# A change to a kernel

A Trainium2 kernel in raw Bass. Each change is traced through the code before it is run; then its result is given, and at the end why.

## The inputs

From the reference program:

~~~python
D_MODEL = 1024
BATCH = 1
SEQ = 256
DEPTH = 1
CHUNK = 64
EPS = 1e-6
N_BRANCH = 2
CONV_DIM = D_MODEL
CONV_WIDTH = 3
SSM_EXPAND = 2
D_SSM = SSM_EXPAND * D_MODEL
SSM_HEAD_DIM = 64
SSM_HEADS = D_SSM // SSM_HEAD_DIM
SSM_GROUPS = 8
SSM_STATE = 128
SSM_CONV_WIDTH = 4
SSM_CONV_DIM = D_SSM + 2 * SSM_GROUPS * SSM_STATE
DT_MIN = 1e-3
DT_MAX = 1e-1
D_FF = 4 * D_MODEL
N_MOD = 6
HEAD_DIM = 64
FOX_HEADS = 8
DIFF_HEADS = 4
FOX_WIDTH = FOX_HEADS * HEAD_DIM
DIFF_WIDTH = DIFF_HEADS * 2 * HEAD_DIM
MIX_WIDTH = FOX_WIDTH + DIFF_WIDTH
IN_WIDTH = 3 * FOX_WIDTH + FOX_HEADS + 3 * DIFF_WIDTH
D_FF_2 = ((8 * D_MODEL // 3 + 255) // 256) * 256
BLOCK_Q = 128
_drawn_inputs = setup_inputs
def setup_inputs(seed=0):
    out = dict(first_inputs(seed))
    for name, value in second_inputs(seed + 1).items():
        if name != "x":
            out[name + "_2"] = value
    return out
def setup_inputs(seed=0):
    import zlib
    import numpy as np
    out = dict(_drawn_inputs(seed))
    spreads = {}
    factors = {'ssm_conv_b': 8.0,
     'd_skip': 7.037,
     'ssm_norm_w': 3.275,
     'ln1_g_2': 8.0,
     'ln2_g_2': 8.0,
     'b_f_2': 8.0,
     'fox_qk_g_2': 8.0,
     'diff_qk_g_2': 8.0,
     'diff_lam_2': 3.197,
     'diff_norm_g_2': 26.428}
    for name, (base, spread) in spreads.items():
        noise = np.random.default_rng([zlib.crc32(name.encode()), seed]).standard_normal(out[name].shape)
        drawn = base * np.exp(spread * noise) if base else spread * noise
        out[name] = __import__('jax').numpy.asarray(drawn.astype(out[name].dtype))
    for name, factor in factors.items():
        out[name] = (out[name] * factor).astype(out[name].dtype)
    return out
~~~

## The kernel

This version passes the check below. Parts that the changes do not touch are left out, as marked.

~~~python
from contextlib import ExitStack
import numpy as np
import concourse.bass as bass
from concourse import mybir
F32 = mybir.dt.float32
F32R = mybir.dt.float32r
I32 = mybir.dt.int32
ALU = mybir.AluOpType
ACT = mybir.ActivationFunctionType
AX_X = mybir.AxisListType.X
P = 128
T = 256
TT = T // P
D = 1024
KB = D // P
CW = 256
NB = CW // P
DSSM = 2 * D
HEADS = 32
GROUPS = 8
HD = 64
DFF1 = 4 * D
DFF2 = 2816
EPS = 1e-6
NEG = -1.0e30
LAM_INIT = 0.2
NRAW, NHL, NACC, NF = 3, 3, 3, 4
NA0 = 2 * D // CW
U1, YC, YS, MG, U2, HID, U3, MX, U4, HID2 = 0, 8, 16, 32, 40, 48, 80, 88, 96, 104
class Step:
    def __init__(self, kind, j, part, kts, cols, act, kt0=0, k=0, nk=1):
        self.kind, self.j, self.part, self.kts, self.cols = kind, j, part, kts, cols
        self.act, self.kt0, self.k, self.nk = act, kt0, k, nk
        self.tokens_out = kind in ("dt", "fv", "dv", "fg")
        self.last = k == nk - 1
        self.g = None
        self.full = kts * cols == KB * CW
        self.tile = None
def plan():
    steps = []
    def add(kind, j, w, r0, rows, c0, cols, act, kt0=0, k=0, nk=1):
        steps.append(Step(kind, j, (w, r0, rows, c0, cols), rows // P, cols, act, kt0, k, nk))
    w_in = "w_in"
    GL, CB, CC, CX, Z, XBC = 0, 2 * D, 3 * D, 4 * D, 5 * D, 5 * D + DSSM
    DT = XBC + DSSM + 2 * GROUPS * P
# ... lines 46 to 94 left out
def tile_rows(w, part, kts):
    name, r0, rows, c0, cols = part
    return w[name][0][r0:r0 + rows, c0:c0 + cols].reshape(kts, P, cols).transpose(1, 0, 2).reshape(P, kts * cols)
N_VEC = 3 * HEADS + 8 + 4 * HD
# ... lines 99 to 120 left out
def build(nc, a, out):
    steps = plan()
    NS = len(steps)
    first = {}
    for n, s in enumerate(steps):
        first.setdefault((s.kind, s.j, s.k), n)
    start_of = {}
    for n, s in enumerate(steps):
        start_of.setdefault(s.kind, n)
    QK_ORDER = [(s.kind, s.j) for s in steps if s.kind in ("dq", "dk", "fq", "fk")]
    X0, C0, Z0, I0 = (start_of[k] for k in ("xbc", "cc", "z", "dq"))
    SCAN0 = C0 + 1
    NCOL = 12 * KB - NB * NA0
    XCOL = 2 * KB
    ACOL = NCOL - KB
    col_step = [1 + m if m < XCOL else SCAN0 + 17 + m - XCOL if m < ACOL else start_of["o2"] + 2 + m - ACOL
                for m in range(NCOL)]
    col_at = {n: m for m, n in enumerate(col_step)}
    MOD1_AT, MOD2_AT, MOD3_AT, MOD4_AT = (col_step[c - NB * NA0 - 1] + 3 for c in (48, 64, 88, 96))
    tick_at = {(I0 + slot // NB, slot % NB): m
               for m, slot in enumerate((6, 7, 9, 10, 14, 15, 16, 18, 20, 21, 22, 23, 24, 25))}
    LO_NB = 1
    last_ticks = range(len(tick_at), 21)
    stream = [("ada", n) for n in range(NA0)] + [("step", 0), ("step", 1)]
    for n in range(2, NS):
        stream.append(("step", n))
        if n - 4 in col_at:
            stream.append(("col", col_at[n - 4]))
    raw_stream = [item for item in stream if item[0] != "col"]
    raw_at = {item: r for r, item in enumerate(raw_stream)}
    with ExitStack() as ctx, ExitStack() as programs:
        def sb(name, shape, dt=F32, stack=ctx):
            return stack.enter_context(nc.sbuf_tensor(name, shape, dt))
        sems = {}
        class Sems:
            def __call__(self, name):
                if name not in sems:
                    sems[name] = ctx.enter_context(nc.semaphore(name))
                return sems[name]
        S = Sems()
# ... lines 161 to 181 left out
        stg = sb("stg", [P, 2, T + 3])
        cv = sb("cv", [P, 2, T])
        cct = sb("cct", [P, 2, T])
        gt = sb("gt", [P, 2, T])
# ... lines 186 to 189 left out
        DIAG = [diag_a[:, 0, :], diag_a[:, 1, :], diag_b[:, 0, :], diag_b[:, 1, :]]
# ... lines 191 to 200 left out
        EX = [ex[:, 0, :], ex[:, 1, :]] + [t_[:, :, :].rearrange("p a b -> p (a b)")[:, 0:3 * P] for t_ in (gt, cct)]
# ... lines 202 to 237 left out
        acc = [ctx.enter_context(nc.psum_tensor(f"acc{i}", [P, 512], F32)) for i in range(NACC)]
        M0, M1, M2, M3, M4 = (ctx.enter_context(nc.psum_tensor(f"m{i}", [P, 512], F32)) for i in range(5))
# ... lines 240 to 242 left out
        ssm_w = par[:, 2, :]
        SH = [mod[:, 0:8], mod[:, 24:32], None, mod[:, 48:56], mod[:, 72:80]]
        SCL = [mod[:, 8:16], mod[:, 32:40], None, mod[:, 56:64], mod[:, 80:88]]
        GATE = [mod[:, 16:24], mod[:, 40:48], mod[:, 64:72], mod[:, 88:96]]
        LN = [ln_cols[:, 0:8], ln_cols[:, 8:16], None, ln2_cols[:, 0:8], ln2_cols[:, 8:16]]
        NORM_U = [U1, U2, None, U3, U4]
        NEG_LAM = small[:, 0:1]
        def dest(i):
            for base, hi, lo, n0 in ((HID2, hidh, hidl, 0), (U4, uh, ul, 0), (MX, mxh, mxl, None), (U3, uh, ul, 0),
                                     (HID, hidh, hidl, 0), (U2, uh, ul, 0), (MG, ych, ycl, 0), (YS, ysh, ysl, 0),
                                     (YC, ych, ycl, 0), (U1, uh, ul, 0)):
                if i >= base:
                    b = i - base
                    if n0 is None:
                        b = (b + 4) % 8
                    return hi[:, b, :], lo[:, b, :]
        def operands(base):
            return {U1: (uh, ul), YC: (ych, ycl), YS: (ysh, ysl), MG: (ych, ycl), U2: (uh, ul), HID: (hidh, hidl),
                    U3: (uh, ul), MX: (mxh, mxl), U4: (uh, ul), HID2: (hidh, hidl)}[base]
        def raw_of(item, s=None):
            slot = raw_at[item] % NRAW
            return raw[:, slot, 0:s.kts, 0:s.cols] if s else raw[:, slot, :, :]
        def ada_of(n):
            return raw_of(("ada", n)).rearrange("p k c -> p (k c)").rearrange("p (b k) -> p b k", k=D)
        def wait_raw(eng, item):
            r = raw_at[item]
            eng.wait_ge(S(f"raw_in{r % NRAW}"), 16 * (r // NRAW + 1))
        N_CONST = 20
        def drained(s, nb):
            i = NB * s.j + nb
            if s.kind in ("dq", "dk", "fq", "fk"):
                return "qk_raw", NB * QK_ORDER.index((s.kind, s.j)) + nb + 1
            return {
                "dt": ("dt_z", nb + 1), "fg": ("fg_z", nb + 1), "xbc": ("cv_init", i + 1), "cc": ("cc_out", i + 1),
                "cx": ("cx_in", i + 1), "cb": ("f_ready", YC + i + 1), "gc": ("gate", i + 1), "gs": ("gate", 9 + i),
                "co": ("gate_used", i + 1), "so": ("gate_used", 9 + i), "z": ("sz_done", i + 1),
                "wo": ("x_ready", i + 1), "dn": ("x_ready", KB + i + 1), "o2": ("x_ready", 3 * KB + i + 1),
                "d2": ("x_ready", 4 * KB + i + 1), "up": ("relu", i + 1), "gt": ("silu_g", i + 1),
                "u2": ("f_ready", HID2 + i + 1), "dv": ("v_out", i + 1), "fv": ("v_out", 5 + i),
            }[s.kind]
        def product_with(w):
            return w // 2 if w < 8 else w - 4
        def product_of(w):
            return product_with(w) if 0 <= w < 16 and (w >= 8 or w % 2) else None
        def split_late(n):
            return I0 <= n < start_of["o2"]
        def z_blocks(zs):
            return range(NB * (zs - 5), NB * (zs - 4)) if 5 <= zs < 9 else range(8, 16) if zs == 9 else ()
        unfinished = [0]
        for s_ in steps:
            unfinished.append(unfinished[-1] + (not s_.last))
        def wait_step(eng, n):
            if steps[n].last:
                eng.wait_ge(S("acc_ready"), steps[n].g + NB)
            else:
                eng.wait_ge(S("part_done"), unfinished[n + 1])
        block = programs.enter_context(nc.Block())
        @block.sync
        def _(sp):
            sp.dma_start(cact[:, 0, :], a["c_rows"][0:1, :].to_broadcast([P, D])).then_inc(S("c_in"), 16)
            sp.dma_start(par_all[:, :], a["params"]).then_inc(S("par_in"), 16)
            for item in stream:
                kind, n = item
                if kind == "col":
                    if n == 0:
                        sp.wait_ge(S("pc"), N_CONST)
                    elif n == XCOL:
                        sp.wait_ge(S("y_done"), HEADS)
                    elif n == ACOL:
                        sp.wait_ge(S("pv_done"), 12)
                    if n >= 2:
                        sp.wait_ge(S("col_sum"), n - 1)
                    sp.dma_start(colw[:, n % 2, :], a["ada_cols"][n]).then_inc(S(f"col_in{n % 2}"), 16)
                    continue
                r = raw_at[item]
                if r >= NRAW:
                    before, b = raw_stream[r - NRAW]
                    if before == "step":
                        sp.wait_ge(S("lo_ready"), b + 1)
                    else:
                        sp.wait_ge(S("ada_sum"), b + 1)
                if kind == "step":
# ... lines 325 to 335 left out
            for b in range(KB):
                sp.wait_ge(S("x_ready"), 4 * KB + b + 1)
                sp.dma_start(out[:, b * T:(b + 1) * T], xT[:, b, :]).then_inc(S("out_done"), 16)
            sp.wait_ge(S("out_done"), 16 * KB)
        @block.gpsimd
        def _(pool):
            pool.memset(ident[:, :], 0.0).then_inc(S("pc"), 1)
            pool.memset(ones[:, :], 1.0).then_inc(S("pc"), 1)
            pool.memset(blk64[:, :], 0.0).then_inc(S("pc"), 1)
            pool.memset(tri[:, :], 1.0).then_inc(S("pc"), 1)
            pool.memset(min_st[:, :], 0.0).then_inc(S("pc"), 1)
            pool.memset(mask_ts[:, :], 0.0).then_inc(S("pc"), 1)
            pool.memset(eps[:, :], EPS).then_inc(S("pc"), 1)
            pool.memset(stg[:, :, 0:3], 0.0).then_inc(S("pc"), 1)
            distf = ex[:, 0, :]
            disti = ex[:, 1, :].bitcast(I32)
            pool.iota(disti[:, 0:P], pattern=[[1, P]], base=0, channel_multiplier=-1).then_inc(S("pc"), 1)
            pool.iota(disti[:, P:3 * P], pattern=[[1, T]], base=-P, channel_multiplier=-1).then_inc(S("pc"), 1)
            pool.wait_ge(S("pc"), 10)
            pool.affine_select(out=ident[:, :], in_=ident[:, :], compare_op=ALU.not_equal, fill=1.0, base=0,
                               pattern=[[-1, P]], channel_multiplier=1).then_inc(S("pc"), 1)
            for i, o in enumerate((0, HD)):
                pool.wait_ge(S("pc"), 11 + i)
                pool.memset(blk64[o:o + HD, o:o + HD], 1.0).then_inc(S("pc"), 1)
            pool.wait_ge(S("pc"), 13)
            pool.affine_select(out=tri[:, :], in_=tri[:, :], compare_op=ALU.is_ge, fill=0.0, base=0,
                               pattern=[[1, T]], channel_multiplier=-1).then_inc(S("pc"), 1)
            pool.affine_select(out=min_st[:, :], in_=min_st[:, :], compare_op=ALU.is_ge, fill=NEG, base=0,
                               pattern=[[1, T]], channel_multiplier=-1).then_inc(S("pc"), 1)
            pool.tensor_copy(distf, disti).then_inc(S("pc"), 1)
            pool.wait_ge(S("pc"), 16)
            for dst, src in ((mask_ts, mask_ts[:, :]), (dist_ts, distf)):
                pool.affine_select(out=dst[:, 0:P], in_=src[:, 0:P], compare_op=ALU.is_ge, fill=NEG, base=0,
                                   pattern=[[-1, P]], channel_multiplier=1).then_inc(S("pc"), 1)
                pool.affine_select(out=dst[:, P:3 * P], in_=src[:, P:3 * P], compare_op=ALU.is_ge, fill=NEG, base=P,
                                   pattern=[[-1, T]], channel_multiplier=1).then_inc(S("pc"), 1)
            def lo_part(i):
                hi, lo = dest(i)
                pool.wait_ge(S("act_hi"), i + 1)
                pool.tensor_tensor(lo, fr[:, i % NF, :], hi.bitcast(F32), ALU.subtract).then_inc(S("act_lo"), 1)
# ... lines 376 to 393 left out
            for n in range(NS):
# ... lines 395 to 407 left out
                if 0 <= zs < 8:
                    for nb in range(NB):
                        b = NB * zs + nb
                        pool.wait_ge(S("sz_done"), b + 1)
                        pool.wait_ge(S("yadd_done"), b + 1)
                        pool.tensor_tensor(xs[:, b, :], xs[:, b, :], gt[:, nb, :], ALU.mult).then_inc(S("yz_done"), 1)
                for b in z_blocks(zs):
                    lo_part(YS + b)
# ... lines 416 to 437 left out
        def _(act):
            def split_hi(n):
                s = steps[n]
                wait_raw(act, ("step", n))
                if n >= NHL:
                    wait_step(act, n - NHL)
                act.activation(w_hi[:, n % NHL, 0:s.kts, 0:s.cols], raw_of(("step", n), s), ACT.Copy)\
                   .then_inc(S("hi_ready"), 1)
            def hi_part(i, shift=None):
                hi, _ = dest(i)
                x = fr[:, i % NF, :]
                act.wait_ge(S("f_ready"), i + 1)
                if shift is None:
                    act.activation(hi, x, ACT.Copy).then_inc(S("act_hi"), 1)
                else:
                    act.activation(hi, x, ACT.Identity, bias=shift)
                    act.activation(x, x, ACT.Identity, bias=shift).then_inc(S("act_hi"), 1)
            def x_square(i):
                if i < KB:
                    act.wait_ge(S("x_in"), 16)
                else:
                    act.wait_ge(S("x_ready"), i + 1 - KB)
                if i >= 4:
                    act.wait_ge(S("xsum_done"), i - 3)
                act.activation(sq[:, i % 4, :], xT[:, i % KB, :], ACT.Square).then_inc(S("xsq"), 1)
            def log_exp_table():
                act.preload_act_table_set("natural_log_exp_and_others")
            def inverse_root(dst, sums, n, done):
                link(act.activation(dst, sums, ACT.Ln, bias=eps[:, :], scale=1.0 / n))
                act.activation(dst, dst, ACT.Exp, scale=-0.5).then_inc(S(done), 1)
            def x_root(n):
                log_exp_table()
                act.wait_ge(S("xsum_done"), KB * (n + 1))
                inverse_root(rt[:, 0, :], M4[:, 0:T], D, "xroot")
            def x_norm(n):
                if n:
                    x_root(n)
                if NORM_U[n] is not None:
                    for b in range(KB):
                        hi_part(NORM_U[n] + b, SH[n][:, b:b + 1] if b % 2 == 0 else None)
            chain = [0]
            def link(ins):
                chain[0] += 1
                ins.then_inc(S("act_chain"), 1)
                act.wait_ge(S("act_chain"), chain[0])
            def log1p_exp_parts(w, z, k):
                act.wait_ge(S(("dt_z", "fg_z")[k]), NB)
                link(act.activation(w[:, 0, :], z, ACT.Abs))
                act.activation(w[:, 1, :], w[:, 0, :], ACT.Exp, scale=-1.0).then_inc(S("sp_e"), 1)
                act.wait_ge(S("sp_w"), k + 1)
                act.activation(w[:, 3, :], w[:, 2, :], ACT.Ln).then_inc(S("sp_ln"), 1)
            act.wait_ge(S("pc"), N_CONST)
            act.wait_ge(S("par_in"), 16)
            act.wait_ge(S("c_in"), 16)
# ... lines 492 to 502 left out
            def attn_tick(m):
                if m < 16:
                    b, e = m % 2, EX[m % 4]
                    act.wait_ge(S("mx_done"), m + 1)
                    if m == 0:
                        act.wait_ge(S("col_sum"), ACOL)
                    if m >= 4:
                        act.wait_ge(S("tr_done"), product_with(m - 4) + 1)
# ... lines 511 to 515 left out
                if c is not None:
                    act.wait_ge(S("tr_done"), c + 1)
                    if c >= 2:
                        act.wait_ge(S("pv_done"), c - 1)
                    act.activation(sc[:, c % 2, :], M3[:, 0:3 * P], ACT.Copy).then_inc(S("pt_done"), 1)
                c = product_of(m - 4)
                if c is not None and c < 4:
                    act.wait_ge(S("o_copied"), c + 1)
                    act.activation(sq[:, 0, :], cv[:, c % 2, :], ACT.Square).then_inc(S("osq"), 1)
                c = product_of(m - 5)
                if c is not None and c < 4:
                    act.wait_ge(S("osum"), c + 1)
                    if c:
                        act.wait_ge(S("f_ready"), MX + c)
                    inverse_root(sq[:, 1, :], M0[:, 0:T], P, "oroot")
                if c is not None and c >= 4 and c % 2:
# ... lines 532 to 537 left out
            for n in range(NS):
# ... lines 539 to 555 left out
                for nb in range(NB):
                    bank = acc[(s.g + nb) % NACC]
                    ps, free = bank[:, 0:T], S(drained(s, nb)[0])
                    takes = s.last and s.kind in ("xbc", "cc", "gc", "z", "gs", "up", "dq", "dk", "fq", "fk", "fv",
                                                  "dv", "gt")
                    if takes:
                        act.wait_ge(S("acc_ready"), s.g + nb + 1)
                    elif pending:
                        hi_part(pending.pop())
                    if s.kind == "xbc":
                        i = NB * s.j + nb
                        fb = (i + 16) % 32
                        if i >= 2:
                            act.wait_ge(S("conv_done"), i - 1)
                            act.wait_ge(S("silu_done"), i - 1)
                        if i == 1:
                            act.wait_ge(S("c2_in"), 16)
                            act.activation(cact[:, 1, :], cact[:, 1, :], ACT.Silu).then_inc(S("cact"), 1)
                        act.activation(stg[:, i % 2, 3:T + 3], ps, ACT.Copy).then_inc(S("stg_ready"), 1)
                        act.activation(cv[:, i % 2, :], ps, ACT.Identity, bias=ssm_b[:, fb:fb + 1],
                                       scale=ssm_w[:, 96 + fb:97 + fb]).then_inc(free, 1)
                    if s.kind == "cc":
                        if s.j:
                            act.wait_ge(S("cx_in"), NB * (s.j - 1) + nb + 1)
                        act.activation(cct[:, nb, :], ps, ACT.Copy).then_inc(free, 1)
                    if s.kind in ("gc", "gs"):
                        c = (4 * (s.kind == "gs") + s.j) * NB + nb
                        if c >= NB:
                            act.wait_ge(S("gate_used"), c - NB + 1)
                        if c >= 8:
                            act.wait_ge(S("yz_done"), 16)
                        act.activation(gt[:, nb, :], ps, ACT.Sigmoid).then_inc(free, 1)
                    if s.kind == "z":
                        i = NB * s.j + nb
                        if i >= 2:
                            act.wait_ge(S("yz_done"), i - 1)
                        else:
                            act.wait_ge(S("gate_used"), 8)
                        act.activation(gt[:, nb, :], ps, ACT.Silu).then_inc(free, 1)
                    if s.kind == "up":
                        i = NB * s.j + nb
                        if i >= 2:
                            act.wait_ge(S("f_ready"), HID + i - 1)
                        act.activation(gt[:, nb, :], ps, ACT.Relu).then_inc(free, 1)
                    if s.kind == "gt":
                        i = NB * s.j + nb
                        if i >= 2:
                            act.wait_ge(S("f_ready"), HID2 + i - 1)
                        act.activation(gt[:, nb, :], ps, ACT.Silu).then_inc(free, 1)
                    if s.kind in ("dq", "dk", "fq", "fk"):
                        b = {"dq": 0, "dk": 4, "fq": 8, "fk": 12}[s.kind] + NB * s.j + nb
                        if nb == 0 and QK_ORDER.index((s.kind, s.j)):
                            act.wait_ge(S("qsum_done"), QK_ORDER.index((s.kind, s.j)))
                        act.activation(sq[:, 2 + nb, :], ps, ACT.Square).then_inc(S("qsq"), 1)
                        act.activation(qk[:, b, :], ps, ACT.Copy).then_inc(free, 1)
                    if s.kind in ("fv", "dv"):
                        o = (4 * (s.kind == "dv")) * P + s.j * CW
                        act.activation(v[:, nb, o:o + CW], ps, ACT.Copy).then_inc(free, 1)
                    prev = steps[n - 1].kind if n else ""
                    if nb == 0 and prev in ("dq", "dk", "fq", "fk"):
                        jq += 1
                        act.wait_ge(S("qsum_done"), jq)
                        if jq > 1:
                            act.wait_ge(S("qbc_done"), jq - 1)
                        act.activation(qs[:, :], M0[:, 0:8], ACT.Copy).then_inc(S("qsum_read"), 1)
                        act.wait_ge(S("qsum_read"), jq)
                        inverse_root(qr[:, :], qs[:, :], HD, "qroot")
                    if X0 <= n and NB * (n - X0) + nb - 1 in range(32):
                        i = NB * (n - X0) + nb - 1
                        fb = (i + 16) % 32
                        dst = xs[:, fb, :] if fb < 16 else bct[:, fb - 16, :]
                        act.wait_ge(S("conv_done"), i + 1)
                        act.activation(dst, cv[:, i % 2, :], ACT.Silu).then_inc(S("silu_done"), 1)
                    if takes and pending:
                        hi_part(pending.pop())
                    base = {"cb": YC, "so": MG, "up": HID, "u2": HID2}.get(s.kind)
                    if base is not None and s.last:
                        pending.append(base + NB * s.j + nb)
                    for kind, norm in (("wo", 1), ("dn", 2), ("o2", 4)):
                        if s.kind == kind and s.last:
                            x_square(KB * norm + NB * s.j + nb)
                    q = NB * (n - SCAN0) + nb
                    if 0 <= q < HEADS:
                        if q % 4 == 0:
                            g = q // 4
                            act.wait_ge(S("scores"), g + 1)
                            if g == 0:
                                act.wait_ge(S("col_sum"), XCOL)
                            if g >= 2:
                                act.wait_ge(S("mul_done"), 4 * (g - 1))
                            act.activation(sc[:, g % 2, :], M3[:, 0:3 * P], ACT.Copy).then_inc(S("sc_done"), 1)
                        act.wait_ge(S("seg_done"), q + 1)
                        if q >= 2:
                            act.wait_ge(S("y_done"), q - 1)
                        act.activation(ex[:, q % 2, :], seg[:, q % 2, :], ACT.Exp).then_inc(S("exp_done"), 1)
                    if (n, nb) in tick_at:
                        attn_tick(tick_at[n, nb])
                    if split_late(n) and nb == 0:
                        split_hi(n + 2)
                if s.kind == "dt":
                    log1p_exp_parts(dtr[:, 1:6, :], dtr[:, 0, :], 0)
                if s.kind == "fg":
                    log1p_exp_parts(dtr[:, 1:6, 0:16], dtr[:, 0, 0:16], 1)
                for b in z_blocks(zs):
# ... lines 660 to 673 left out
        def _(pe):
            free = {}
            def take(bank):
                if bank in free:
                    pe.wait_ge(S(free[bank][0]), free[bank][1])
            pe.wait_ge(S("pc"), N_CONST)
            def x_sum(i):
                b = i % KB
                if b == 0:
                    take("M4")
                pe.wait_ge(S("xsq"), i + 1)
                pe.matmul(M4[:, 0:T], ones[:, :], sq[:, i % 4, :], start=(b == 0), stop=(b == KB - 1))\
                  .then_inc(S("xsum_done"), 1)
                if b == KB - 1:
                    free["M4"] = ("xroot", i // KB + 1)
            for i in range(KB):
                x_sum(i)
            def product(n, nb):
                s = steps[n]
                g = s.g + nb
                H, L = operands(s.act)
# ... lines 695 to 724 left out
            def scan_slot(q):
                if q % 4 == 0 and q < HEADS:
# ... lines 727 to 730 left out
                    B, C = bct[:, g, :], bct[:, GROUPS + g, :]
# ... lines 732 to 753 left out
            def x_transpose(i):
                bank = ("M3", "M4")[i % 2]
                pe.wait_ge(S("silu_done"), 16 + i + 1)
                take(bank)
                b = (M3, M4)[i % 2]
                for t in range(TT):
                    ins = pe.transpose(b[:, t * P:(t + 1) * P], xs[:, i, t * P:(t + 1) * P], ident[:, :])
                ins.then_inc(S("xs_t"), 1)
                free[bank] = ("xdt_done", i + 1)
            def z_spread(g, name):
                take(name)
                pe.wait_ge(S("zroot"), g // 4 + 1)
                for t in range(TT):
                    ins = pe.matmul({"M3": M3, "M4": M4}[name][:, t * P:(t + 1) * P],
                                    zr[:, g, t:t + 1].to_broadcast([P, P]), ident[:, :], start=True, stop=True)
                ins.then_inc(S("zbc_done"), 1)
                free[name] = ("f_ready", YS + NB * (g + 1))
            def attn_tick(m):
# ... lines 772 to 806 left out
                if c is not None:
                    pe.wait_ge(S("pt_done"), c + 1)
                    pt = sc[:, c % 2, :]
                    pe.wait_ge(S("v_out"), NB * (c // 2 + 1 if c < 4 else 2 + c // 4))
                    if c < 4:
                        lo_, n_, o = 512 + c * P, P, 0
# ... lines 813 to 919 left out
        def _(dve):
            chain = [0]
            def link(ins):
                chain[0] += 1
                ins.then_inc(S("dve_chain"), 1)
                dve.wait_ge(S("dve_chain"), chain[0])
            def split_lo(n):
                s = steps[n]
                dve.wait_ge(S("hi_ready"), n + 1)
                hi, lo = (w[:, n % NHL, 0:s.kts, 0:s.cols] for w in (w_hi, w_lo))
                dve.tensor_tensor(lo, raw_of(("step", n), s), hi.bitcast(F32), ALU.subtract).then_inc(S("lo_ready"), 1)
            def f_slot(i):
                if i >= NF:
                    dve.wait_ge(S("act_lo"), i - NF + 1)
                return fr[:, i % NF, :]
            def make_gain(n):
                link(dve.scalar_tensor_tensor(gain[:, n, :], SCL[n], 1.0, LN[n], ALU.add, ALU.mult))
            def x_norm(n):
                dve.wait_ge(S("xroot"), n + 1)
                for b in range(KB):
                    if NORM_U[n] is None:
                        dve.scalar_tensor_tensor(xT[:, b, :], xT[:, b, :], final_w[:, b:b + 1], rt[:, 0, :], ALU.mult,
                                                 ALU.mult).then_inc(S("x_ready"), 1)
                    else:
                        i = NORM_U[n] + b
                        f = f_slot(i)
                        ins = dve.scalar_tensor_tensor(f, xT[:, b, :], gain[:, n, b:b + 1], rt[:, 0, :], ALU.mult,
                                                       ALU.mult)
                        if b % 2:
                            link(ins)
                            ins = dve.tensor_scalar(f, f, SH[n][:, b:b + 1], None, ALU.add)
                        ins.then_inc(S("f_ready"), 1)
            def softplus(w, z, k, sign):
                dve.wait_ge(S("sp_e"), k + 1)
                link(dve.tensor_scalar(w[:, 2, :], w[:, 1, :], 1.0, None, ALU.add))
                dve.tensor_scalar(w[:, 4, :], w[:, 2, :], -1.0, None, ALU.add).then_inc(S("sp_w"), 1)
                dve.wait_ge(S("sp_w"), k + 1)
                link(dve.tensor_tensor(w[:, 4, :], w[:, 1, :], w[:, 4, :], ALU.subtract))
                link(dve.reciprocal(w[:, 0, :], w[:, 2, :]))
                link(dve.tensor_tensor(w[:, 4, :], w[:, 4, :], w[:, 0, :], ALU.mult))
                dve.wait_ge(S("sp_ln"), k + 1)
                link(dve.tensor_tensor(w[:, 4, :], w[:, 4, :], w[:, 3, :], ALU.add))
                link(dve.tensor_scalar(w[:, 0, :], z, sign, 0.0, ALU.mult, ALU.max))
                link(dve.tensor_tensor(w[:, 4, :], w[:, 4, :], w[:, 0, :], ALU.add))
            def early_ada(n):
                wait_raw(dve, ("ada", n))
                if n == 0:
                    dve.wait_ge(S("cact"), 1)
                for b in range(NB):
                    w, c = ada_of(n)[:, b, :], NB * n + b
                    ins = dve.tensor_tensor_reduce(w, w, cact[:, 0, :], 1.0, ada_b[:, c:c + 1], ALU.mult, ALU.add,
                                                   mod[:, c:c + 1])
                ins.then_inc(S("ada_sum"), 1)
            dve.wait_ge(S("pc"), N_CONST)
            dve.wait_ge(S("par_in"), 16)
            for n in range(3):
# ... lines 976 to 992 left out
            split_lo(0)
            dve.wait_ge(S("ada_sum"), NA0)
            make_gain(0)
            x_norm(0)
# ... lines 997 to 1012 left out
            def attn_tick(m):
                c = product_of(m - 6)
                if c is not None and c < 4:
                    dve.wait_ge(S("oroot"), c + 1)
                    dve.scalar_tensor_tensor(f_slot(MX + c), cv[:, c % 2, :], small[:, 8:9], sq[:, 1, :], ALU.mult,
                                             ALU.mult).then_inc(S("f_ready"), 1)
                w = m - 1
                if 0 <= w < 16:
# ... lines 1021 to 1029 left out
                if m < 16:
                    b = m % 2
                    bank = (M1, M2)[b]
                    L = seg[:, b, :]
# ... lines 1034 to 1046 left out
                if c is not None and c < 4:
                    dve.wait_ge(S("pv_done"), c + 1)
                    dve.tensor_copy(cv[:, c % 2, :], M4[:, 0:T]).then_inc(S("o_copied"), 1)
                if c is not None and c >= 4 and c % 2:
                    dve.wait_ge(S("pv_done"), c + 1)
                    dve.tensor_copy(f_slot(MX + 4 + (c - 4) // 2), M4[:, 0:T]).then_inc(S("f_ready"), 1)
            def link_l(ins, m):
                ins.then_inc(S("l_done"), 1)
                dve.wait_ge(S("l_done"), m + 1)
            jq = 0
            for n in range(NS):
                s = steps[n]
                if n + 2 < NS and not split_late(n):
                    split_lo(n + 2)
                if n == MOD1_AT:
                    dve.wait_ge(S("col_sum"), 48 - NB * NA0)
                    make_gain(1)
                if n == MOD2_AT:
                    dve.wait_ge(S("col_sum"), 64 - NB * NA0)
                    make_gain(3)
                if n == MOD3_AT:
                    dve.wait_ge(S("col_sum"), 88 - NB * NA0)
                    make_gain(4)
                if n == MOD4_AT:
                    dve.wait_ge(S("col_sum"), 96 - NB * NA0)
                for nb in range(NB):
                    bank = acc[(s.g + nb) % NACC]
                    ps, free = bank[:, 0:T], S(drained(s, nb)[0])
                    ready = lambda: dve.wait_ge(S("acc_ready"), s.g + nb + 1)
                    if s.kind == "dt":
                        ready()
                        dve.tensor_tensor(dtr[:, 0, nb * HEADS:(nb + 1) * HEADS], bank[:, 0:HEADS], hb[:, 0, :],
                                          ALU.add).then_inc(free, 1)
                    if s.kind == "fg":
                        ready()
                        dve.tensor_tensor(dtr[:, 0, nb * 8:(nb + 1) * 8], bank[:, 0:8], bf[:, :], ALU.add).then_inc(free, 1)
                    if s.kind == "xbc":
                        i = NB * s.j + nb
                        fb = (i + 16) % 32
                        dve.wait_ge(S("stg_ready"), i + 1)
                        dve.wait_ge(free, i + 1)
                        for tap in (2, 1, 0):
                            ins = dve.scalar_tensor_tensor(cv[:, i % 2, :], stg[:, i % 2, tap:tap + T],
                                                           ssm_w[:, 32 * tap + fb:32 * tap + fb + 1], cv[:, i % 2, :],
                                                           ALU.mult, ALU.add)
                            if tap:
                                link(ins)
                        ins.then_inc(S("conv_done"), 1)
                    slot = NB * (n - X0) + nb
                    if 18 <= slot < 34:
                        i = slot - 18
                        dve.wait_ge(S("xs_t"), i + 1)
                        dve.tensor_tensor(xdt[:, :, i * P:(i + 1) * P].rearrange("p t (h d) -> p t h d", d=HD),
                                          (M3, M4)[i % 2][:, 0:T].rearrange("p (t h d) -> p t h d", t=TT, d=HD),
                                          dt_sb[:, :, 2 * i:2 * i + 2].unsqueeze(3).to_broadcast([P, TT, 2, HD]),
                                          ALU.mult).then_inc(S("xdt_done"), 1)
                    if s.kind == "cx":
                        ready()
                        if s.j == 0 and nb == 0:
                            dve.wait_ge(S("silu_done"), 32)
                        b = NB * s.j + nb
                        dve.wait_ge(S("cc_out"), b + 1)
                        dve.tensor_tensor(stg[:, nb, 3:T + 3], ps, cct[:, nb, :], ALU.mult).then_inc(free, 1)
                        dve.wait_ge(free, b + 1)
                        link(dve.tensor_scalar(cv[:, nb, :], stg[:, nb, 3:T + 3], conv_w[:, 16 + b:17 + b], None, ALU.mult))
                        link(dve.scalar_tensor_tensor(cv[:, nb, :], stg[:, nb, 2:T + 2], conv_w[:, 8 + b:9 + b],
                                                      cv[:, nb, :], ALU.mult, ALU.add))
                        dve.scalar_tensor_tensor(cv[:, nb, :], stg[:, nb, 1:T + 1], conv_w[:, b:b + 1], cv[:, nb, :],
                                                 ALU.mult, ALU.add).then_inc(S("cx_done"), 1)
                    if s.kind == "cb":
# ... lines 1117 to 1119 left out
                        dve.wait_ge(S("cx_done"), NB * s.j + nb + 1)
                        dve.tensor_tensor(f, ps, cv[:, nb, :], ALU.mult).then_inc(S("f_ready"), 1)
                    if s.kind == "co":
                        ready()
                        dve.wait_ge(S("gate"), NB * s.j + nb + 1)
                        dve.tensor_tensor(mc[:, NB * s.j + nb, :], ps, gt[:, nb, :], ALU.mult).then_inc(S("gate_used"), 1)
                    if s.kind == "so" and s.last:
                        ready()
                        dve.wait_ge(S("gate"), 8 + NB * s.j + nb + 1)
                        dve.tensor_tensor(cv[:, nb, :], ps, gt[:, nb, :], ALU.mult).then_inc(S("gate_used"), 1)
                        dve.wait_ge(S("gate_used"), 8 + NB * s.j + nb + 1)
                        i = MG + NB * s.j + nb
                        dve.tensor_tensor(f_slot(i), cv[:, nb, :], mc[:, NB * s.j + nb, :], ALU.add)\
                           .then_inc(S("f_ready"), 1)
                    for kind, gate in (("wo", 0), ("dn", 1), ("o2", 2), ("d2", 3)):
                        if s.kind == kind and s.last:
                            ready()
                            b = NB * s.j + nb
                            dve.scalar_tensor_tensor(xT[:, b, :], ps, GATE[gate][:, b:b + 1], xT[:, b, :], ALU.mult,
                                                     ALU.add).then_inc(S("x_ready"), 1)
                    if s.kind == "up":
                        i = HID + NB * s.j + nb
                        dve.wait_ge(S("relu"), NB * s.j + nb + 1)
                        dve.tensor_tensor(f_slot(i), gt[:, nb, :], gt[:, nb, :], ALU.mult).then_inc(S("f_ready"), 1)
                    if s.kind == "u2":
                        i = HID2 + NB * s.j + nb
                        ready()
                        dve.wait_ge(S("silu_g"), NB * s.j + nb + 1)
                        dve.tensor_tensor(f_slot(i), ps, gt[:, nb, :], ALU.mult).then_inc(S("f_ready"), 1)
                    q = NB * (n - SCAN0) + nb
                    if 0 <= q < HEADS + 2:
                        seg_slot(q)
                    prev = steps[n - 1] if n else None
                    if nb == 1 and prev and prev.kind in ("dq", "dk", "fq", "fk"):
                        dve.wait_ge(S("qbc_done"), jq)
                        base, gcol = {"dq": (0, small[:, 7:8]), "dk": (4, qk_gain[:, 3:4]), "fq": (8, small[:, 6:7]),
                                      "fk": (12, qk_gain[:, 1:2])}[prev.kind]
                        for half in range(NB):
# ... lines 1158 to 1177 left out
                    if n == X0 + 2 and nb == 0:
                        dve.wait_ge(S("ac_done"), 1)
                        dve.tensor_scalar(nac[:, :, :].rearrange("p a b -> p (a b)"), M3[:, 0:TT * HEADS], -1.0, None,
                                          ALU.mult).then_inc(S("nac_done"), 1)
                if s.kind == "dt":
                    softplus(dtr[:, 1:6, :], dtr[:, 0, :], 0, 1.0)
                    flat = lambda t_: t_[:, :, :].rearrange("p a b -> p (a b)")
                    link(dve.tensor_copy(flat(dt_sb), dtr[:, 5, :]))
                    dve.tensor_tensor(dta[:, :, :], dt_sb[:, :, :], nega[:, :].unsqueeze(1).to_broadcast([P, TT, HEADS]),
                                      ALU.mult).then_inc(S("dta_done"), 1)
                if s.kind == "fg":
                    softplus(dtr[:, 1:6, 0:16], dtr[:, 0, 0:16], 1, -1.0)
                    dve.tensor_copy(nlf[:, :, :].rearrange("p a b -> p (a b)"), dtr[:, 5, 0:16])\
                       .then_inc(S("nlf_done"), 1)
                zs = n - Z0
                for b in z_blocks(zs):
                    g = b // NB
                    bank = M3 if zs == 9 and g % 2 else M4
                    dve.wait_ge(S("zbc_done"), g + 1)
                    dve.scalar_tensor_tensor(f_slot(YS + b), xs[:, b, :], norm_w[:, b:b + 1], bank[:, 0:T], ALU.mult,
                                             ALU.mult).then_inc(S("f_ready"), 1)
                if n - 1 in col_at:
                    m = col_at[n - 1]
                    c = NB * NA0 + m
                    if c == 48:
                        dve.wait_ge(S("cact"), 2)
                    dve.wait_ge(S(f"col_in{m % 2}"), 16 * (m // 2 + 1))
                    w = colw[:, m % 2, :]
                    dve.tensor_tensor_reduce(w, w, cact[:, int(c >= 48), :], 1.0, ada_b[:, c:c + 1], ALU.mult, ALU.add,
                                             mod[:, c:c + 1]).then_inc(S("col_sum"), 1)
                if s.kind == "wo" and s.j == 3:
                    x_norm(1)
                if s.kind == "dn" and s.j == 3 and s.last:
                    x_norm(2)
                    x_norm(3)
                if s.kind == "fv" and s.j == 1:
                    for m in last_ticks:
                        attn_tick(m)
                if s.kind == "o2" and s.j == 3:
                    x_norm(4)
def kernel(**inputs):
    import numpy as _np
    import concourse.bacc as _bacc
    from concourse import mybir as _mybir
    from concourse.bass_utils import run_bass_kernel_spmd as _run
    nc = _bacc.Bacc("TRN2", target_bir_lowering=False, num_devices=1, dynamic_dma_scratch_size=1024)
# ... lines 1224 to 1238 left out
    for name, x in laid.items():
        x = _np.ascontiguousarray(x)
        arrays[f"in_{name}"] = x
        args[name] = nc.dram_tensor(f"in_{name}", x.shape, _mybir.dt.from_np(x.dtype), kind="ExternalInput").ap()
    out = nc.dram_tensor("out", (P, KB * T), F32, kind="ExternalOutput").ap()
# ... lines 1244 to 1247 left out
~~~

## The check

Each version is built for the chip and then run in the instruction-level simulator with its race detector on. The run must end, and the outputs must be finite and agree with the reference within bounds. A version can fail by a data race, a semaphore race, a deadlock, NaN or inf, wrong values, a read of memory that it has not written, or a refusal by the build. The simulator fills memory that was never written with NaN and refuses most reads of bytes that still belong to an earlier tile.

## Change 1, to the kernel above

~~~diff
--- before.py
+++ after.py
@@ -131,12 +131,16 @@
     X0, C0, Z0, I0 = (start_of[k] for k in ("xbc", "cc", "z", "dq"))
     SCAN0 = C0 + 1
     NCOL = 12 * KB - NB * NA0
-    XCOL = 2 * KB
     ACOL = NCOL - KB
-    col_step = [1 + m if m < XCOL else SCAN0 + 17 + m - XCOL if m < ACOL else start_of["o2"] + 2 + m - ACOL
-                for m in range(NCOL)]
-    col_at = {n: m for m, n in enumerate(col_step)}
-    MOD1_AT, MOD2_AT, MOD3_AT, MOD4_AT = (col_step[c - NB * NA0 - 1] + 3 for c in (48, 64, 88, 96))
+    U0, W0 = start_of["up"], start_of["dn"]
+    col_step = [SCAN0 + 17 + m if m < W0 - SCAN0 - 17 else W0 + (m - (W0 - SCAN0 - 17)) // 2 if m < ACOL
+                else start_of["o2"] + 2 + m - ACOL for m in range(NCOL)]
+    col_at = {}
+    for m, n in enumerate(col_step):
+        col_at.setdefault(n, []).append(m)
+    assert col_step[40 - NB * NA0 - 1] + 2 < U0 and col_step[ACOL - 1] + 1 < start_of["dq"]
+    MOD1_AT, MOD4_AT = (col_step[c - NB * NA0 - 1] + 2 for c in (40, 96))
+    MOD2_AT, MOD3_AT = W0, start_of["dq"] - 1
     tick_at = {(I0 + slot // NB, slot % NB): m
                for m, slot in enumerate((6, 7, 9, 10, 14, 15, 16, 18, 20, 21, 22, 23, 24, 25))}
     LO_NB = 1
@@ -144,8 +148,8 @@
     stream = [("ada", n) for n in range(NA0)] + [("step", 0), ("step", 1)]
     for n in range(2, NS):
         stream.append(("step", n))
-        if n - 4 in col_at:
-            stream.append(("col", col_at[n - 4]))
+        for m in col_at.get(n - 4, ()):
+            stream.append(("col", m))
     raw_stream = [item for item in stream if item[0] != "col"]
     raw_at = {item: r for r, item in enumerate(raw_stream)}
     with ExitStack() as ctx, ExitStack() as programs:
@@ -273,11 +277,11 @@
             if s.kind in ("dq", "dk", "fq", "fk"):
                 return "qk_raw", NB * QK_ORDER.index((s.kind, s.j)) + nb + 1
             return {
-                "dt": ("dt_z", nb + 1), "fg": ("fg_z", nb + 1), "xbc": ("cv_init", i + 1), "cc": ("cc_out", i + 1),
+                "dt": ("dt_z", nb + 1), "fg": ("fg_z", nb + 1), "xbc": ("conv_done", i + 1), "cc": ("cc_out", i + 1),
                 "cx": ("cx_in", i + 1), "cb": ("f_ready", YC + i + 1), "gc": ("gate", i + 1), "gs": ("gate", 9 + i),
                 "co": ("gate_used", i + 1), "so": ("gate_used", 9 + i), "z": ("sz_done", i + 1),
                 "wo": ("x_ready", i + 1), "dn": ("x_ready", KB + i + 1), "o2": ("x_ready", 3 * KB + i + 1),
-                "d2": ("x_ready", 4 * KB + i + 1), "up": ("relu", i + 1), "gt": ("silu_g", i + 1),
+                "d2": ("x_ready", 4 * KB + i + 1), "up": ("f_ready", HID + i + 1), "gt": ("silu_g", i + 1),
                 "u2": ("f_ready", HID2 + i + 1), "dv": ("v_out", i + 1), "fv": ("v_out", 5 + i),
             }[s.kind]
         def product_with(w):
@@ -306,7 +310,6 @@
                 if kind == "col":
                     if n == 0:
                         sp.wait_ge(S("pc"), N_CONST)
-                    elif n == XCOL:
                         sp.wait_ge(S("y_done"), HEADS)
                     elif n == ACOL:
                         sp.wait_ge(S("pv_done"), 12)
@@ -566,14 +569,12 @@
                         i = NB * s.j + nb
                         fb = (i + 16) % 32
                         if i >= 2:
-                            act.wait_ge(S("conv_done"), i - 1)
                             act.wait_ge(S("silu_done"), i - 1)
                         if i == 1:
                             act.wait_ge(S("c2_in"), 16)
                             act.activation(cact[:, 1, :], cact[:, 1, :], ACT.Silu).then_inc(S("cact"), 1)
-                        act.activation(stg[:, i % 2, 3:T + 3], ps, ACT.Copy).then_inc(S("stg_ready"), 1)
                         act.activation(cv[:, i % 2, :], ps, ACT.Identity, bias=ssm_b[:, fb:fb + 1],
-                                       scale=ssm_w[:, 96 + fb:97 + fb]).then_inc(free, 1)
+                                       scale=ssm_w[:, 96 + fb:97 + fb]).then_inc(S("cv_init"), 1)
                     if s.kind == "cc":
                         if s.j:
                             act.wait_ge(S("cx_in"), NB * (s.j - 1) + nb + 1)
@@ -596,7 +597,7 @@
                         i = NB * s.j + nb
                         if i >= 2:
                             act.wait_ge(S("f_ready"), HID + i - 1)
-                        act.activation(gt[:, nb, :], ps, ACT.Relu).then_inc(free, 1)
+                        act.activation(gt[:, nb, :], ps, ACT.Relu).then_inc(S("relu"), 1)
                     if s.kind == "gt":
                         i = NB * s.j + nb
                         if i >= 2:
@@ -640,7 +641,7 @@
                             g = q // 4
                             act.wait_ge(S("scores"), g + 1)
                             if g == 0:
-                                act.wait_ge(S("col_sum"), XCOL)
+                                act.wait_ge(S("pc"), N_CONST)
                             if g >= 2:
                                 act.wait_ge(S("mul_done"), 4 * (g - 1))
                             act.activation(sc[:, g % 2, :], M3[:, 0:3 * P], ACT.Copy).then_inc(S("sc_done"), 1)
@@ -1059,16 +1060,16 @@
                 if n + 2 < NS and not split_late(n):
                     split_lo(n + 2)
                 if n == MOD1_AT:
-                    dve.wait_ge(S("col_sum"), 48 - NB * NA0)
+                    dve.wait_ge(S("col_sum"), 40 - NB * NA0)
                     make_gain(1)
                 if n == MOD2_AT:
-                    dve.wait_ge(S("col_sum"), 64 - NB * NA0)
+                    dve.wait_ge(S("col_sum"), 48 - NB * NA0)
+                if n == MOD3_AT:
+                    dve.wait_ge(S("col_sum"), ACOL)
                     make_gain(3)
-                if n == MOD3_AT:
-                    dve.wait_ge(S("col_sum"), 88 - NB * NA0)
                     make_gain(4)
                 if n == MOD4_AT:
-                    dve.wait_ge(S("col_sum"), 96 - NB * NA0)
+                    dve.wait_ge(S("col_sum"), NCOL)
                 for nb in range(NB):
                     bank = acc[(s.g + nb) % NACC]
                     ps, free = bank[:, 0:T], S(drained(s, nb)[0])
@@ -1083,15 +1084,15 @@
                     if s.kind == "xbc":
                         i = NB * s.j + nb
                         fb = (i + 16) % 32
-                        dve.wait_ge(S("stg_ready"), i + 1)
-                        dve.wait_ge(free, i + 1)
+                        dve.wait_ge(S("cv_init"), i + 1)
                         for tap in (2, 1, 0):
-                            ins = dve.scalar_tensor_tensor(cv[:, i % 2, :], stg[:, i % 2, tap:tap + T],
-                                                           ssm_w[:, 32 * tap + fb:32 * tap + fb + 1], cv[:, i % 2, :],
+                            o = 3 - tap
+                            ins = dve.scalar_tensor_tensor(cv[:, i % 2, o:T], ps[:, 0:T - o],
+                                                           ssm_w[:, 32 * tap + fb:32 * tap + fb + 1], cv[:, i % 2, o:T],
                                                            ALU.mult, ALU.add)
                             if tap:
                                 link(ins)
-                        ins.then_inc(S("conv_done"), 1)
+                        ins.then_inc(free, 1)
                     slot = NB * (n - X0) + nb
                     if 18 <= slot < 34:
                         i = slot - 18
@@ -1140,7 +1141,7 @@
                     if s.kind == "up":
                         i = HID + NB * s.j + nb
                         dve.wait_ge(S("relu"), NB * s.j + nb + 1)
-                        dve.tensor_tensor(f_slot(i), gt[:, nb, :], gt[:, nb, :], ALU.mult).then_inc(S("f_ready"), 1)
+                        dve.tensor_tensor(f_slot(i), ps, gt[:, nb, :], ALU.mult).then_inc(S("f_ready"), 1)
                     if s.kind == "u2":
                         i = HID2 + NB * s.j + nb
                         ready()
@@ -1196,8 +1197,7 @@
                     dve.wait_ge(S("zbc_done"), g + 1)
                     dve.scalar_tensor_tensor(f_slot(YS + b), xs[:, b, :], norm_w[:, b:b + 1], bank[:, 0:T], ALU.mult,
                                              ALU.mult).then_inc(S("f_ready"), 1)
-                if n - 1 in col_at:
-                    m = col_at[n - 1]
+                for m in col_at.get(n - 1, ()):
                     c = NB * NA0 + m
                     if c == 48:
                         dve.wait_ge(S("cact"), 2)
~~~

### Trace

1. Hunks in order.
- Schedule: XCOL goes. Columns 0.. start at SCAN0+17, run one per step until W0, then two per step. col_at holds lists, and MOD1..MOD4 move.
- stream: a list of cols after step n.
- drained: xbc is freed by conv_done, up by f_ready.
- sync: col 0 waits for pc and y_done.
- ACT xbc: the stg copy and the conv_done wait go; cv_init is now a plain count.
- ACT up: the increment goes to relu by name.
- ACT scan: the g == 0 wait becomes pc.
- DVE MODs: waits for 24, 32, ACOL and NCOL.
- DVE xbc: taps read ps, shifted by o.
- DVE up: ps times gt.
- DVE column loop: runs over a list.

2. Constants. NA0 = 2·1024/256 = 8 and NB = 2, so NCOL = 96 − 16 = 80 and ACOL = 72. Columns m = 0..71 must be summed before the ACOL wait is met.

3. Conv taps. For tap 2, o = 1: `cv[:, i % 2, 1:T]` takes `ps[:, 0:T-1]`. The old stg[2:2+T] held a zero and then x[0..254], so the result is the same and element 0 keeps its ACT value. Tap 0, o = 3, gives 253 elements on each side. One operand is PSUM and one SBUF, legal on VectorE. No zero column is needed any more.

4. Does ACT overlap the DVE in that bank? DVE waits `cv_init >= i+1`, which the ACT read increments on completion. PE may reuse the bank only at conv_done i+1, the last tap. The first two taps are linked. ACT's rewrite of cv for i ≥ 2 waits silu_done i−1, which itself follows conv_done i−1. This closes.

5. Up. ACT writes relu(ps) to gt and increments relu; DVE waits relu i+1 and multiplies ps·relu(ps), equal to relu squared. The bank frees at f_ready HID+i+1, incremented by that multiply. gt reuse waits f_ready HID+i−1. Same values, ordered.

6. Column 0. The stream places it after step SCAN0+21, with y_done ≥ 32. The scan's seg_slot runs for q < 34, to step SCAN0+16. This was the position and the wait of old column XCOL, so the sync queue is not stopped earlier than before. The ACT g == 0 wait protected scan memory from early columns; none is loaded before y_done 32 now.

7. Step positions from the printed kinds and widths (part of plan is left out). After C0: cc, cx, cb are 4 each (12); gc and co 4 each (8). z is 2048/256 = 8 steps. gs is 4; so has 2048 rows, hence two parts for each of 4 outputs, 8 steps. wo is 4. Sum 44, so U0 = C0+44 = SCAN0+43. up is 4096/256 = 16 steps, so W0 = SCAN0+59. dn has 4096 rows, four parts by four outputs, 16 steps: W0..W0+15. The tick slots up to 25 from I0 span 13 steps, which matches dq, dk, fq, fk, dv, fv (12) plus fg all at or after dq; so dq = W0+16.

8. The count is tested against the first assert. col_step[23] = SCAN0+40; plus 2 is SCAN0+42 < SCAN0+43. It holds, by one, which fits the count.

9. Second assert. W0 − SCAN0 − 17 = 42, so columns 0..41 go singly at SCAN0+17..SCAN0+58. Columns 42..71 go in pairs: 42, 43 at W0; 56, 57 at W0+7; 70, 71 at W0 + 29//2 = W0+14. `col_step[ACOL-1] + 1` = W0+15 < W0+16. It holds, so the build goes on.

10. Paired loads. Load m waits col_sum ≥ m−1, so loading 44 needs 43 sums, up to column 42, the former tenant of slot 0. Loading 45 needs 44. DVE makes those sums at the end of iteration W0+1, while sync has already sent steps through W0+5. Nothing DVE needs before that point is behind the blocked load.

11. Where is each column summed? `for m in col_at.get(n - 1, ())` stands near the bottom of iteration n, after the nb loop. Column 23 is summed at the bottom of SCAN0+41; MOD1_AT = SCAN0+42 waits for 24 at its top. This closes. MOD2_AT = W0 waits for 32; column 31 has step SCAN0+48 and is summed in SCAN0+49. This closes too.

12. MOD3_AT = dq − 1 = W0+15. At the top of that iteration DVE runs `dve.wait_ge(S("col_sum"), ACOL)`, value 72. By the end of W0+14 it has processed the lists up to step W0+13, columns 68 and 69, so col_sum is 70. Columns 70 and 71 belong to step W0+14 and are summed where n − 1 = W0+14, at the bottom of iteration W0+15, behind this wait on the same queue. Does another engine increment col_sum? The only printed increment is DVE's tensor_tensor_reduce. DVE stands at 70 waiting for 72.

13. How sensitive is that to step 7? W0 − SCAN0 = 60 gives 43 single columns and (71−43)//2 = 14, the same stop. Only 61 or more, or a step between dn and dq, would avoid it. The assert's margin admits exactly the failing equality.

14. Remaining: GATE[0] at wo reads columns 0..7, summed by SCAN0+25, with later col_in waits carrying col_sum back through sync. GATE[1] follows the W0 wait. NCOL at MOD4_AT = col_step[79]+2 comes after its sum at +1. These hold.

15. Forecast: races and values in the conv, up and column buffers close. The DVE's wait for col_sum 72 stands before its own last two increments, on every schedule, and ends in a deadlock in the last dn step. The residual doubt is the unseen plan order.

Verdict before the run: it deadlocks (chance of passing: 8 in 100).

### Result

The version deadlocked.

~~~text
DeadlockException: Deadlock detected!
simulate(): machine quiescent with 27 timeline(s) still parked — deadlock:
  core 0 I-12100: parked on SemWait { wait: SyncWait { sync_type: semaphore, id: 113, ant_name: Some("col_sum"), wait_mode: sem_ge_imm, wait_value: Some(72), wait_reg: None }, receive_overhead_ns: 7 }
  core 0 I-2118: parked on SemWait { wait: SyncWait { sync_type: semaphore, id: 115, ant_name: Some("x_ready"), wait_mode: sem_ge_imm, wait_value: Some(15), wait_reg: None }, receive_overhead_ns: 4 }
  core 0 I-410: parked on SemWait { wait: SyncWait { sync_type: semaphore, id: 108, ant_name: Some("lo_ready"), wait_mode: sem_ge_imm, wait_value: Some(96), wait_reg: None }, receive_overhead_ns: 0 }
  core 0 I-7962: parked on SemWait { wait: SyncWait { sync_type: semaphore, id: 129, ant_name: Some("xsq"), wait_mode: sem_ge_imm, wait_value: Some(23), wait_reg: None }, receive_overhead_ns: 29 }
  core 0 I-879: parked on SemWait { wait: SyncWait { sync_type: semaphore, id: 117, ant_name: Some("act_hi"), wait_mode: sem_ge_imm, wait_value: Some(81), wait_reg: None }, receive_overhead_ns: 35 }
[cut]
~~~

## Trying a fix

Step 12 of the trace found this: `col_sum` 72 is DVE's wait at the top of `MOD3_AT`, before columns 70 and 71 are summed at the bottom of that iteration. The waits for `x_ready` 15, `xsq` 23, `act_hi` 81 and `lo_ready` 96 follow from it. The wait belongs below those sums, before `x_norm(3)`.

~~~diff
--- before.py
+++ after.py
@@ -1065,8 +1065,4 @@
                 if n == MOD2_AT:
                     dve.wait_ge(S("col_sum"), 48 - NB * NA0)
-                if n == MOD3_AT:
-                    dve.wait_ge(S("col_sum"), ACOL)
-                    make_gain(3)
-                    make_gain(4)
                 if n == MOD4_AT:
                     dve.wait_ge(S("col_sum"), NCOL)
@@ -1206,4 +1202,8 @@
                     dve.tensor_tensor_reduce(w, w, cact[:, int(c >= 48), :], 1.0, ada_b[:, c:c + 1], ALU.mult, ALU.add,
                                              mod[:, c:c + 1]).then_inc(S("col_sum"), 1)
+                if n == MOD3_AT:
+                    dve.wait_ge(S("col_sum"), ACOL)
+                    make_gain(3)
+                    make_gain(4)
                 if s.kind == "wo" and s.j == 3:
                     x_norm(1)
~~~

Columns 70 and 71 are already loaded, since column 71 needs only 70 sums, so DVE reaches 72 before the moved wait. Both gains then precede `x_norm(3)` in the same iteration, and `GATE[2]` and attention come later. The second assert admits exactly this place. The remaining risk is a fault after the last dn step that the deadlock hid, such as one in the memory that `colw` shares with left-out tensors. Chance of passing: 88 in 100.

The patched version passed the check.

The pass confirms that DVE reaches 72 once the wait stands below its own sums, and that the stop hid no second fault that the check can see; the patched version was not run on a chip. The patch cures the fault and keeps the whole change: only the place of one wait and two `make_gain` calls moves. Scheduling the last pair of columns one step earlier, with a stricter second assert, would do too. That was not run.

## Why change 1 failed

The deciding rule comes from the code: an in-order queue cannot pass a wait whose increments it issues later itself. Before the change, the `+ 3` in `MOD3_AT` put the wait two iterations after the last sum that it counted. The Trainium skill's page on debugging hangs lists unsatisfiable semaphore waits as a cause of hangs, so a chip would hang too (not run).

The trace in hindsight. The forecast was right, and step 12 decided it.
Step 13 is incomplete at "Only 61 or more": a distance of 58 gives 41 singles and (71−41)//2 = 15. Then `col_step[ACOL - 1] + 1` equals W0+16 and the assert refuses the build before any wait.
Step 7 rested on left-out `plan` lines. The result supports it: `lo_ready` 96 fits a stop at n = 92, which is W0+15 if one `dt` step and 16 `xbc` steps precede C0.
The last sentence of step 3 holds for the `xbc` convolution only: the `cx` taps still read `stg[:, nb, 2:T + 2]` and `stg[:, nb, 1:T + 1]`, so columns 1 and 2 of `stg` must still be zero, and the change keeps their memset.
The patched version leaves the conv and `up` edits untouched, which supports steps 3 to 5 in the simulator only.

To carry over. When a change reschedules producers and moves a counted wait on the same engine, place the last increment and the wait within the loop body: a wait at the top of iteration n cannot count sums issued at the bottom of n, even if an assert on step numbers holds.
